# A change to a kernel

A Trainium2 kernel in raw Bass. Each change is traced through the code before it is run; then its result is given, and at the end why.

## The inputs

From the reference program:

~~~python
D_MODEL = 1024
BATCH = 1
SEQ = 256
DEPTH = 1
ATTN_HEADS = 8
ATTN_KV_HEADS = 2
ATTN_HEAD_DIM = 128
IDX_HEADS = 4
IDX_HEAD_DIM = 64
TOPK_MAX = 256
Q_BLOCK = 128
ROPE_THETA = 500000.0
ROPE_FRACTION = 4
SSD_EXPAND = 2
SSD_D_INNER = SSD_EXPAND * D_MODEL
SSD_HEAD_DIM = 64
SSD_HEADS = SSD_D_INNER // SSD_HEAD_DIM
SSD_GROUPS = 4
SSD_STATE = 128
SSD_CONV = 4
SSD_CHUNK = 128
SSD_CONV_CH = SSD_D_INNER + 2 * SSD_GROUPS * SSD_STATE
MEM_LEN = 256
MEM_HEADS = 4
MEM_HEAD_DIM = D_MODEL // MEM_HEADS
PEER_HEADS = 8
PEER_N_KEYS = 128
PEER_N_EXPERTS = PEER_N_KEYS * PEER_N_KEYS
PEER_KEY_DIM = 128
PEER_TOPK = 16
PEER_TOKEN_BLOCK = 128
N_BRANCHES = 2
EPS = 1e-6
IN_SPLIT_SIZES = (
    ATTN_HEADS * ATTN_HEAD_DIM,
    ATTN_KV_HEADS * ATTN_HEAD_DIM,
    ATTN_KV_HEADS * ATTN_HEAD_DIM,
    IDX_HEADS * IDX_HEAD_DIM,
    IDX_HEAD_DIM,
    IDX_HEADS,
    SSD_D_INNER,
    SSD_CONV_CH,
    SSD_HEADS,
    N_BRANCHES * D_MODEL,
)
GRID_W = 64
CTX_LEN = 256
def setup_inputs(seed=0):
    out = dict(first_inputs(seed))
    for name, value in second_inputs(seed + 1).items():
        if name != "x":
            out[name + "_2"] = value
    return out
def setup_inputs(seed=0):
    import zlib
    import numpy as np
    out = dict(_drawn_inputs(seed))
    spreads = {}
    factors = {'d_skip': 4.212,
     'ssd_norm_g': 3.249,
     'norm_cross_g': 7.531,
     'norm_mem_g': 6.914,
     'norm_ffn_g': 21.568,
     'norm_final_g': 7.733,
     'ctx_2': 47.303,
     'c_ctx_2': 30.348,
     'hg_norm_2': 11.442,
     'sgu_norm_g_2': 9.429,
     'sgu_norm_b_2': 50.197,
     'b_spatial_2': 10.561,
     'conv_b_2': 35.52,
     'norm_ffn_2': 5.251}
    for name, (base, spread) in spreads.items():
        noise = np.random.default_rng([zlib.crc32(name.encode()), seed]).standard_normal(out[name].shape)
        drawn = base * np.exp(spread * noise) if base else spread * noise
        out[name] = __import__('jax').numpy.asarray(drawn.astype(out[name].dtype))
    for name, factor in factors.items():
        out[name] = (out[name] * factor).astype(out[name].dtype)
    return out
~~~

## The kernel

This version passes the check below. Parts that the changes do not touch are left out, as marked.

~~~python
from contextlib import ExitStack
import itertools
import numpy as np
import concourse.bass as bass
from concourse import mybir
P = 128
T = 256
TT = T // P
D = 1024
KC = D // P
EPS = 1e-6
TWO_PI = [6.28125, float(np.float32(2 * np.pi - 6.28125) // 2**-20 * 2**-20), 0.0]
# ... lines 13 to 19 left out
SH, SP_, SG, SN = 32, 64, 4, 128
# ... lines 21 to 153 left out
def plan_banks():
# ... lines 155 to 200 left out
    groups = [(c, g) for c in range(TT) for g in range(SG)]
# ... lines 202 to 204 left out
    for k in range(len(groups) + 1):
# ... lines 206 to 219 left out
        if k >= 1:
            c, g = groups[k - 1]
            turn("yd", c, g)
# ... lines 223 to 361 left out
    def by(self, ins, n=1):
# ... lines 363 to 370 left out
def build(nc, A):
    B = plan_banks()
    with ExitStack() as ctx:
# ... lines 374 to 388 left out
        arena = sb("arena", [P, 32768])
        scratch = sb("scratch", [P, 2048])
        hres = sb("residual", [P, TT, D])
# ... lines 392 to 432 left out
        in_mem = sem("mem_loaded")
# ... lines 434 to 439 left out
        names = """norm_sq norm_ms norm_root xn_ready act_ready rope_ready xbc_ready attn_masked attn_exp
            attn_prob dt_abs dt_l adt_ready acs_ready acs_exp seg_exp m_ready adtb_ready xdtd_ready
            y_ready mem_v merged_ready cl_ready cprob gate_sc gate_exp idx_ready onehot_ready
# ... lines 443 to 447 left out
            a3_lo_ready x3_hi_ready x3_lo_ready hi_ready hi_used lo_ready ffn_lo_ready ffn_down_lo_ready
            x1_hi_ready x1_lo_ready x2_hi_ready x2_lo_ready rest_ready column_ready square_made
            slots_negated gated_made hidden_ready hidden_made summed""".split()
        S = {n: sem(n) for n in names}
        def C(name):
            o, w = CONST[name]
            return const[:, o:o + w]
        def col(name):
            o, w = COLS[name]
            return cols[:, o:o + w]
        def row(name):
            o, w = ROWS[name]
            return rows[:, o:o + w]
        def area(off, *dims):
            n = int(np.prod(dims))
            assert off + n <= 32768, (off, dims)
            v = arena[:, off:off + n]
            if len(dims) == 1:
                return v
            names_ = "abcd"[:len(dims)]
            return v.rearrange(f"p ({' '.join(names_)}) -> p {' '.join(names_)}",
                               **{k: d for k, d in zip(names_[1:], dims[1:])})
        def raw(e):
            if e < F0:
                g = SPLIT_IN_RING[e]
                return ring[:, g % RING, :], ring_loaded[g % RING], 16 * (g // RING + 1)
            r = e - F0
            return FR[:, r % FRING, :], ffn_loaded[r % FRING], 16 * (r // FRING + 1)
        def rest_count(e):
            early, late = E0["merge"], E0["cross_q"]
            if e < early:
                return S["rest_ready"], e + 1
            if e < late:
                return S["lo_ready"], e - early + 1
            if e < UD:
                return S["rest_ready"], e - (late - early) + 1
            return S["lo_ready"], e - UD + (late - early) + 1
        def bank(name):
            return ps[:, B.at[name][0], :]
        def claim(name, turn=None):
            b, n = B.at[name]
            if turn is not None:
                nc.tensor.wait_ge(bank_free[b], turn * B.per[name] + (n - 1))
            elif n > 1:
                nc.tensor.wait_ge(bank_free[b], n - 1)
            return ps[:, b, :]
        def filled(ins, name):
            ins.then_inc(bank_full[B.at[name][0]], 1)
        def arrived(eng, name, turn=None):
            b, n = B.at[name]
            eng.wait_ge(bank_full[b], n if turn is None else turn * B.per[name] + n)
            return ps[:, b, :]
        def freed(eng, name, turn=None):
            b, n = B.at[name]
            eng.wait_ge(bank_free[b], n if turn is None else turn * B.per[name] + n)
        def free(ins, name):
            ins.then_inc(bank_free[B.at[name][0]], 1)
        TOK = area(0, TT, 2048)
        XBC = area(4096, 24, T)
        ZT = area(10240, TT, 2048)
        GT = area(14336, 16, T)
        QT = area(18432, 8, T)
        KT = area(20480, 2, T)
        IQT = area(20992, 2, T)
        IKT = area(21504, T)
        IKD = area(21760, TT, P)
        RELU = area(22016, 4, 2, T)
        SC = area(24064, 4, T)
        LG = [area(25088, 8, P), area(26112, 8, T)]
        PT = area(28160, 2, 8, P)
        ROPE = area(32256, 2, TT, 24)
        ROPET = area(22016, 5, 96)
        RT = area(22656, 2, TT * 160)
        XS = area(18432, TT, 2048)
        YT_ = area(22528, TT, 2048)
        BTOK = area(0, SG, P)
        EM = area(26624, 2, 8, P)
        ADTB = scratch[:, :].rearrange("p (b h l) -> p b h l", b=2, h=8)
        CBM = area(28672, TT, SG, P)
        XDTD = area(4096, 2048)
        STATE = area(6144, SG, 512)
        YT = area(4096, 16, T)
        MT = area(30208, KC, T)
        SQUARES = area(29184, D)
        MEMX = area(2048, TT, D)
        MKT = area(18432, KC, T)
        MV = area(20480, TT, D)
        MG = area(26624, KC, T)
        CQT = area(8192, KC, T)
        CL = [area(0, 4, T), area(1024, 4, T)]
        CPT = area(2048, 2, 4, T)
        ADS1 = area(2048, 2, 512)
        COT = area(10240, KC, T)
        QPT = area(0, 16, T)
        SK = area(4096, TT, 16, P)
        SK2 = area(8192, 16, P)
        CAND = area(10240, PH, 256)
        CAND2 = area(12288, PH, 256)
        ADA = arena[0:2, 0:2048].rearrange("p (b n) -> p b n", b=4)
        OH = area(14336, 2048)
        TOPV = area(16384, 16, PTOP)
        TOPI = area(16640, 16, PTOP)
        TOPIF = area(16896, 16, PTOP)
        SCV = area(17152, PH, PTOP)
        SCI = area(17280, PH, PTOP)
        CIA = area(17408, 2, P)
        CIAF = area(17664, 2, P)
        EAB = area(31744, TT, 3, P)
        SMX = area(18304, TT, PH)
        KEYS = area(18432, 16, P)
        CX = area(22528, TT, D)
        CXT = area(6144, KC, T)
        CPJ = area(24576, TT, 1536)
        CLF = area(27648, TT, 1024)
        CKK = area(29696, TT, 1024)
        WT = area(0, P, T)
        FR = area(0, FRING, 1024)
        PJ = area(6144, TT, 3584)
        LF = area(13312, TT, 1024)
        K2 = area(15360, TT, 1024)
        K2T = area(17408, 2, HH, T)
        Q2T = area(19456, HH, T)
        ZQ = [area(20480, HH, 8, P), area(0, HH, 8, P)]
        SM = [area(28160, HH, P), small[:, 512:1024].rearrange("p (h n) -> p h n", h=HH)]
        ZP = [area(28672, 2, HH, P), area(16384, 2, HH, P)]
        ADS = area(24576, 3, 512)
        HS = area(29696, 2, HH, P)
        LEV = area(30720, 15, P)
        GSPAN = scratch[:, :].rearrange("p (d n) -> p d n", d=2)
        SQO = area(20480, TT, 512)
        SQV = area(22528, TT, 512)
        T512 = area(22528, 4, 512)
        GB = area(24576, 2, D)
        GBD = area(22528, 2, KC, P)
        FIN1 = small[:, 0:D]
        R2 = area(4096, N_ROWS2)
        FIN2 = area(30720, D)
        CV = area(17408, 2, T)
        GE = area(19456, 2, T)
        HF = area(20480, T)
        WSP = small[:, 0:512].rearrange("p (h n) -> p h n", h=HH)
        smx = sb("softmax_stats", [P, TT, 4, 8])
        warmed = sb("warmed", [P, 16])
        c2s = sb("silu_of_conditions", [P, KC, 2])
        gst = sb("mixer_stats", [P, 4, 2, TT, HH])
        lo = lambda a, b: small[:, a:b]
        DT = lo(0, 64).rearrange("p (c h) -> p c h", c=TT)
        DTS = lo(64, 128).rearrange("p (c h) -> p c h", c=TT)
        DTL = lo(128, 192).rearrange("p (c h) -> p c h", c=TT)
        ADT = lo(256, 320).rearrange("p (c h) -> p c h", c=TT)
        ACS = lo(320, 448).rearrange("p (c h) -> p c h", c=4)
        EAC = lo(448, 512).rearrange("p (c h) -> p c h", c=TT)
        DTE = lo(544, 576)
        NEGA = lo(576, 608)
        IW = lo(608, 616).rearrange("p (c h) -> p c h", c=TT)
        ident = C("ident")
        XN = scratch[:, :].rearrange("p (t d) -> p t d", t=TT)
        ROWHOT = scratch[:, 0:1024].rearrange("p (u v n) -> p u v n", u=2, v=4)
        COLUMN = column_onehots
        AT = [column_onehots[:, :, :, :].rearrange("p u v n -> p (u v n)").rearrange("p (h t) -> p h t", h=4),
              slots[:, :, :]]
        ADA_EARLY = [h0[0:2, b].rearrange("p h n -> p (h n)") for b in range(2)]
        UNITS = small[:, :].rearrange("p (s t) -> p s t", s=4)
        UNITS_IN = scratch[:, 1024:2048].rearrange("p (s t) -> p s t", s=4)
        GATED = slots
        by_level = lambda ap: ap.rearrange("p (l n) -> p l n", l=7)
        ZK = [[by_level(area(24576 + 896 * h, 896)) for h in range(HH)],
# ... lines 615 to 691 left out
        def _(pool):
# ... lines 693 to 704 left out
            def adt_rows(k):
                c, g = k // SG, k % SG
                if k > 1:
                    arrived(pool, ("row", (k - 2) // SG, (k - 2) % SG, 1))
# ... lines 709 to 722 left out
            for k in range(2, TT * SG):
# ... lines 724 to 780 left out
        def _(pe):
# ... lines 782 to 919 left out
            def keys_and_queries():
                pe.wait_ge(S["xbc_ready"], 8)
                transposes(("BTr",), [XBC[:, 16 + g, 0:P] for g in range(SG)])
                for c in range(TT):
                    b = claim(("cb", c))
                    for g in range(SG):
# ... lines 926 to 968 left out
            groups = [(c, g) for c in range(TT) for g in range(SG)]
            for k in range(len(groups) + 1):
# ... lines 971 to 986 left out
                if k >= 1:
# ... lines 988 to 993 left out
                    b = claim(("yd", c, g))
# ... lines 995 to 998 left out
                    filled(ins, ("yd", c, g))
# ... lines 1000 to 1010 left out
            for t in range(TT):
                pe.wait_ge(S["xn_ready"], 2 * TT + t + 1)
                for q in range(4):
                    transposes(("yTr", t, q), [YT_[:, t, hsl(4 * q + k)] for k in range(4)])
# ... lines 1015 to 1295 left out
        def _(act):
# ... lines 1297 to 1364 left out
            def evacuate_z(b):
                for t in range(TT):
                    evacuate(("z", b, t), ZT[:, t, b * 512:(b + 1) * 512], f=ACT.Silu)
# ... lines 1368 to 1383 left out
                    evacuate(("qTr", t, h), QT[:, 4 * h:4 * h + 4, tsl(t)], src=quarters)
            evacuate(("kTr",), KT.rearrange("p k t -> p (k t)"))
            evacuate(("iqTr",), IQT.rearrange("p k t -> p (k t)"))
            evacuate(("ikTr",), IKT, src=lambda b: b[:, 0:T])
            act.wait_ge(S["dt_abs"], 1)
            func(NEGA, row("a_log"), ACT.Exp).then_inc(S["neg_a"], 1)
            step(func(DTS, DTS, ACT.Exp, scale=-1.0))
            func(DTL, DTS, ACT.Ln, bias=1.0).then_inc(S["dt_l"], 1)
            for t in range(TT):
                for r in range(2):
                    evacuate(("idx", t, r), RELU[:, 2 * t + r], f=ACT.Relu, scale=IDH ** -0.5, src=halves)
            with act.Fori(0, 2) as i:
                for j in range(8):
                    split_high(E0["in_gate"] + j + 2, i)
                    evacuate(("gate", j), GT[:, i * 8 + j, :], i, f=ACT.Sigmoid, src=lambda b: b[:, 0:T])
            def attention_exp(t):
                act.wait_ge(S["attn_masked"], t + 1)
                for h in range(QH):
                    ins = func(LG[t][:, h, :], LG[t][:, h, :], ACT.Exp, bias=smx[:, t, 1, h:h + 1],
                               scale=DH ** -0.5, accum_out=smx[:, t, 2, h:h + 1])
                ins.then_inc(S["attn_exp"], 1)
            x0 = E0["in_xbc"]
            split_high(x0 + 2)
            warm(ACT.Exp)
            attention_exp(0)
            split_high(x0 + 3)
            split_high(x0 + 4)
            attention_exp(1)
            act.wait_ge(S["acs_ready"], 1)
            step(func(EAC.rearrange("p c h -> p (c h)"), lo(320, 384), ACT.Exp))
            func(DTE, DTE, ACT.Exp).then_inc(S["acs_exp"], 1)
            split_high(x0 + 5)
            def probabilities(t):
                for n in range(2 * (t + 1)):
                    s, h = n // 2, 4 * (n % 2)
                    if t == 1 and n == 0:
                        arrived(act, ("oT", 0, 1))
                    evacuate(("PTr", t, n), PT[:, s, h:h + 4, :], src=quarters)
            def attended(t):
                for kv in range(KVH):
                    evacuate(("oT", t, kv), AT[kv][:, :, tsl(t)], src=quarters)
            for n in range(24):
                if n + 6 <= 24:
                    split_high(x0 + n + 6)
                freed(act, ("xbc", n))
                c = X_ORDER[n]
                func(XBC[:, c, :], XBC[:, c, :], ACT.Silu).then_inc(S["xbc_ready"], 1)
                if n == 1:
                    probabilities(0)
                if n == 2:
                    attended(0)
                if n == 3:
                    probabilities(1)
                if n == 4:
                    attended(1)
                if n == 9:
                    evacuate(("BTr",), BTOK.rearrange("p g n -> p (g n)"))
                if n == 13:
                    norm(1, lambda t: MEMX[:, t, :], lambda t: SQUARES, lambda t: act.wait_ge(in_mem, 16 * TT))
            warm(ACT.Exp)
            for k in range(TT * SG):
                for half in range(2):
                    freed(act, ("row", k // SG, k % SG, half))
                func(EM[:, k % 2], EM[:, k % 2], ACT.Exp).then_inc(S["seg_exp"], 1)
                if k == 0:
                    high_quarters("mT", m_hi, lambda n: freed(act, ("mT", n // 2, n % 2)), "m_hi_ready", MT)
                if 1 <= k <= SG:
                    evacuate(("st", k - 1), STATE[:, k - 1, :])
                if k == 4:
                    modulation_turned(0, 0)
                if k in (3, 7):
                    modulation_rows(0, k // 4)
            modulation_turned(0, 1)
            split_high(E0["mem_k"] + 1)
            def ssd_squares(t):
                act.wait_ge(S["y_ready"], t + 1)
                if t == 1:
                    act.wait_ge(S["norm_sq"], 5)
                func(EM[:, :, :, :].rearrange("p u h l -> p (u h l)"), YT_[:, t, :], ACT.Square,
                     accum_out=stat[:, 0, 2, t:t + 1]).then_inc(S["norm_sq"], 1)
# ... lines 1464 to 1472 stand in the diff
                high_quarter(m - 2, y_hi, YT, lambda n: freed(act, ("yTr", n // 4, n % 4)), "y_hi_ready", 4)
                if m == 2:
                    for kv in range(KVH):
                        func(at_hi[:, 4 * kv:4 * kv + 4, :], AT[kv], ACT.Copy).then_inc(S["at_hi_ready"], 1)
                if m % 4 == 1:
                    for t in range(TT):
                        evacuate(("mv", m // 4 - 1, t), MV[:, t, (m // 4 - 1) * 512:(m // 4) * 512])
            def merged_high(n):
                act.wait_ge(S["merged_ready"], n + 1)
                func(mg_hi[:, n, :], MG[:, n, :], ACT.Copy).then_inc(S["mg_hi_ready"], 1)
            for m in range(2, 26):
                split_high(E0["merge"] + m)
                if m % 3 == 2 and m > 2:
                    merged_high(m // 3 - 1)
            merged_high(7)
            for m in range(2, 9):
                split_high(E0["w_out"] + m)
            norm(3, lambda t: hres[:, t, :], lambda t: XN[:, t, :], lambda t: [freed(act, ("wo", b, t)) for b in range(2)])
            modulation_rows(0, 2)
            high_quarters("a2T", a2_hi, lambda n: freed(act, ("a2T", n // 2, n % 2)), "a2_hi_ready")
            modulation_rows(0, 3)
            for j in range(2, 4):
                modulation_turned(0, j)
            split_high(E0["cross_q"] + 1)
            for n in range(8):
                if n < 7:
                    split_high(E0["cross_q"] + n + 2)
                evacuate(("cq", n), CQT[:, n, :], src=lambda b: b[:, 0:T])
                if n == 0:
                    act.wait_ge(in_ctx, 16 * TT)
                if n < TT:
                    func(XN[:, n, :], CX[:, n, :], ACT.Square, accum_out=stat[:, 0, 4, n:n + 1]).then_inc(S["norm_sq"], 1)
                if n == 3:
                    norm_root(4)
            column_sums(("ad1", "sums"), 16, 8)
            warm(ACT.Exp)
            for t in range(TT):
                act.wait_ge(S["cl_ready"], t + 1)
                for p in range(2):
                    b = arrived(act, ("cl", t, p))
                    for c in range(2):
                        h = 2 * p + c
                        ins = func(CL[t][:, h, :], b[:, c * T:(c + 1) * T], ACT.Exp, bias=smx[:, t, 1, h:h + 1],
                                   scale=MD ** -0.5, accum_out=smx[:, t, 2, h:h + 1])
                    free(ins, ("cl", t, p))
            def evacuate_ctx(b):
                for t in range(TT):
                    evacuate(("cp", b, t), CPJ[:, t, b * 512:(b + 1) * 512])
            evacuate_ctx(0)
            for t in range(TT):
                for m in range(TT):
                    evacuate(("cP", t, m), CPT[:, m, :, tsl(t)], src=quarters)
            for h in range(MH):
                b = halves(arrived(act, ("co", h)))
                func(COT[:, 2 * h:2 * h + 2, :], b, ACT.Copy)
                ins = func(co_hi[:, 2 * h:2 * h + 2, :], b, ACT.Copy)
                ins.then_inc(S["co_hi_ready"], 1)
            for m in range(1, 9):
                split_high(E0["cross_out"] + m)
            norm(5, lambda t: hres[:, t, :], lambda t: XN[:, t, :], lambda t: [freed(act, ("cw", b, t)) for b in range(2)])
            evacuate_ctx(1)
            act.wait_ge(S["y_seeded"], 1)
            high_quarters("a3T", a3_hi, lambda n: freed(act, ("a3T", n // 2, n % 2)), "a3_hi_ready")
            evacuate_ctx(2)
            split_high(E0["peer_q"] + 1)
            for n in range(16):
                split_high(E0["peer_q"] + n + 2)
                evacuate(("pq", n % 8), QPT[:, n, :], n // 8, src=lambda b: b[:, 0:T])
                if n == 1:
                    act.wait_ge(S["ctx_abs"], 1)
                if n in (1, 2):
                    ins = func(CLF[:, n - 1, :], CLF[:, n - 1, :], ACT.Exp, scale=-1.0)
                    ins.then_inc(S["ctx_e"], 1)
                if n in (3, 4):
                    act.wait_ge(S["ctx_e"], n - 2)
                    func(CLF[:, n - 3, :], CLF[:, n - 3, :], ACT.Ln, bias=1.0).then_inc(S["ctx_l"], 1)
                if n == 8:
                    act.wait_ge(S["ctx_nk"], 1)
                if n in (8, 9):
                    func(CKK[:, n - 8, :], CKK[:, n - 8, :], ACT.Exp, scale=-1.0).then_inc(S["ctx_k"], 1)
# ... lines 1553 to 1703 left out
        def _(dve):
# ... lines 1705 to 1707 left out
            def signal(ins, name, wait=None):
                ins.then_inc(S[name], 1)
                if wait is not None:
                    dve.wait_ge(S[name], wait)
            def scale_rows(n, width, x, out, gain=None):
                dve.wait_ge(S["norm_sq"], 2 * n + 2)
                signal(ts(stat[:, 1, n, :], stat[:, 0, n, :], 1.0 / width, EPS, ALU.mult, ALU.add), "norm_ms")
                dve.wait_ge(S["norm_root"], n + 1)
                step(V.reciprocal(stat[:, 3, n, :], stat[:, 2, n, :]))
                for t in range(TT):
                    if gain is None:
                        signal(ts(out(t), x(t), stat[:, 3, n, t:t + 1], None, ALU.mult), "xn_ready")
                    else:
                        signal(stt(out(t), x(t), stat[:, 3, n, t:t + 1], gain, ALU.mult, ALU.mult), "xn_ready")
            def features(name, out, gain, shift=None, chunks=2):
                for t in range(TT):
                    for h in range(chunks):
# ... lines 1725 to 1727 left out
                        if shift is not None:
                            freed(dve, (name, t, h))
                            signal(tt(o, o, bc(shift[:, 4 * h:4 * h + 4], 2, P), ALU.add), "act_ready")
            dve.wait_ge(in_const, 64)
            scale_rows(0, D, lambda t: hres[:, t, :], lambda t: XN[:, t, :])
# ... lines 1733 to 1745 left out
            def add_scaled(sec, i, acc):
# ... lines 1747 to 1755 left out
                signal(stt(acc, w[:, 512:1024], c2s[:, 2 * m + 1, 0:1], acc, ALU.mult, ALU.add), "summed")
# ... lines 1757 to 1774 left out
            signal(ins, "rope_arg")
# ... lines 1776 to 1797 left out
            signal(ins, "rope_ready", 1)
            step(tt(DT, TOK[:, :, 1860:1892], bc(row("dt_bias"), 1, TT), ALU.add))
            signal(stt(DTS, DT, -1.0, DT, ALU.mult, ALU.max), "dt_abs")
            dve.wait_ge(S["dt_l"], 1)
            dve.wait_ge(S["neg_a"], 1)
            step(stt(DT, DT, 0.0, DTL, ALU.max, ALU.add))
            signal(stt(ADT, DT, -1.0, bc(NEGA, 1, TT), ALU.mult, ALU.mult), "adt_ready", 1)
            best = [smx[:, 0, 0, :], smx[:, 1, 0, :]]
            for t in range(TT):
                w = P * (t + 1)
                sc, left = SC[:, 2 * t, 0:w], SC[:, 2 * t + 1, 0:w]
                for r in range(2):
                    freed(dve, ("idx", t, r))
                step(ts(sc, RELU[:, 2 * t, 0, 0:w], IW[:, t, 0:1], None, ALU.mult))
                for h in range(1, IH):
                    step(stt(sc, RELU[:, 2 * t + h % 2, h // 2, 0:w], IW[:, t, h:h + 1], sc, ALU.mult, ALU.add))
                step(tt(sc[:, w - P:w], sc[:, w - P:w], C("causal"), ALU.add))
                for n in range(TOPK // 8):
                    src = sc if n == 0 else left
                    step(V.max(best[t], src))
                    step(V.match_replace(out=left, in_to_replace=best[t], in_values=src, imm_value=TAKEN))
                step(tt(left, left, sc, ALU.not_equal))
                step(stt(left, sc, -1.0e38, left, ALU.is_gt, ALU.mult))
                step(ts(left, left, -OFF, OFF, ALU.mult, ALU.add))
            for t in range(TT):
                w = P * (t + 1)
                for p in range(4):
                    b = arrived(dve, ("lg", t, p)).rearrange("p (c n) -> p c n", c=2)
                    free(tt(LG[t][:, 2 * p:2 * p + 2, :], b[:, :, 0:w], bc(SC[:, 2 * t + 1, 0:w], 1, 2), ALU.add),
                         ("lg", t, p))
                for p in range(4):
                    freed(dve, ("lg", t, p))
                step(V.tensor_reduce(smx[:, t, 0, :], LG[t], AX.X, ALU.max))
                signal(ts(smx[:, t, 1, :], smx[:, t, 0, :], -(DH ** -0.5), None, ALU.mult), "attn_masked")
            def probabilities(t):
                dve.wait_ge(S["attn_exp"], t + 1)
                step(V.reciprocal(smx[:, t, 3, :], smx[:, t, 2, :]))
                signal(tt(LG[t], LG[t], bc(smx[:, t, 3, :], 2, P * (t + 1)), ALU.mult), "attn_prob")
            b = arrived(dve, ("acs",))
            free(cp(ACS, b[:, 0:128].rearrange("p (c h) -> p c h", c=4)), ("acs",))
            freed(dve, ("acs",))
            signal(tt(DTE, ACS[:, 2, :], ACS[:, 0, :], ALU.subtract), "acs_ready")
            def convolve(n):
                pair = [(("xbc", n + u), X_ORDER[n + u]) for u in range(2)]
                base = step.c.n
                for u, (job, c) in enumerate(pair):
                    ts(XBC[:, c, :], arrived(dve, job)[:, 0:T], col("conv_w")[:, 4 * c + 3:4 * c + 4],
                       col("conv_b")[:, c:c + 1], ALU.mult, ALU.add).then_inc(step.c.sem, 1)
                for m, k in enumerate((2, 1)):
                    for u, (job, c) in enumerate(pair):
                        o, b = XBC[:, c, :], bank(job)
                        dve.wait_ge(step.c.sem, base + 2 * m + u + 1)
                        stt(o[:, 3 - k:T], b[:, 0:T - 3 + k], col("conv_w")[:, 4 * c + k:4 * c + k + 1], o[:, 3 - k:T],
                            ALU.mult, ALU.add).then_inc(step.c.sem, 1)
                for u, (job, c) in enumerate(pair):
                    o, b = XBC[:, c, :], bank(job)
                    dve.wait_ge(step.c.sem, base + 4 + u + 1)
                    free(stt(o[:, 3:T], b[:, 0:T - 3], col("conv_w")[:, 4 * c:4 * c + 1], o[:, 3:T], ALU.mult, ALU.add),
                         job)
                step.c.n += 6
            def ssd_inputs(q):
                qs, heads = slice(512 * q, 512 * (q + 1)), slice(8 * q, 8 * q + 8)
                for t in range(TT):
                    b = by_head(arrived(dve, ("xsTr", t, q)))
                    tt(by_head(XS[:, t, qs]), b, bc(DT[:, t, heads], 2, SP_), ALU.mult)
                    free(tt(by_head(YT_[:, t, qs]), b, bc(row("d_skip")[:, heads], 2, SP_), ALU.mult), ("xsTr", t, q))
                for t in range(TT):
                    freed(dve, ("xsTr", t, q))
                if q == 0:
                    dve.wait_ge(S["acs_exp"], 1)
                signal(tt(by_head(XDTD[:, qs]), by_head(XS[:, 0, qs]), bc(DTE[:, heads], 2, SP_), ALU.mult), "xdtd_ready")
            def masked_products():
                for kv in range(KVH):
                    arrived(dve, ("oT", 1, kv))
                for c in range(TT):
                    b = arrived(dve, ("cb", c)).rearrange("p (g l) -> p g l", g=SG)
                    free(tt(CBM[:, c], b, bc(C("upto"), 1, SG), ALU.mult), ("cb", c))
                    freed(dve, ("cb", c))
            convolve(0)
            probabilities(0)
            convolve(2)
# ... lines 1879 to 1890 stand in the diff
                    c, g = k // SG, k % SG
                    for half in range(2):
                        b = arrived(dve, ("row", c, g, half))
                        for j in range(4):
                            h = 8 * g + 4 * half + j
                            ins = ts(EM[:, k % 2, 4 * half + j, :], b[:, hsl(j)], ACS[:, c, h:h + 1], 0.0,
# ... lines 1897 to 1902 stand in the diff
                if k == 3:
                    rest_quarters(m_hi, m_lo, "m_hi_ready", "m_lo_ready", MT)
                if k >= 1:
                    c, g = (k - 1) // SG, (k - 1) % SG
                    gs = slice(g * 512, (g + 1) * 512)
                    if c == 0:
                        b = arrived(dve, ("yd", c, g))
                        free(tt(YT_[:, 0, gs], YT_[:, 0, gs], b, ALU.add), ("yd", c, g))
                    else:
                        b = arrived(dve, ("yo", g))
                        free(tt(by_head(XDTD[:, gs]), by_head(b), bc(EAC[:, 1, 8 * g:8 * g + 8], 2, SP_), ALU.mult),
                             ("yo", g))
                        freed(dve, ("yo", g))
# ... lines 1916 to 1932 stand in the diff
                dve.wait_ge(S["at_hi_ready"], kv + 1)
                half = slice(4 * kv, 4 * kv + 4)
                tt(at_lo[:, half, :], AT[kv], at_hi[:, half, :], ALU.subtract).then_inc(S["at_lo_ready"], 1)
            rest_quarters(y_hi, y_lo, "y_hi_ready", "y_lo_ready", YT, 4)
            def merged_rest(n):
                dve.wait_ge(S["mg_hi_ready"], n + 1)
                tt(mg_lo[:, n, :], MG[:, n, :], mg_hi[:, n, :], ALU.subtract).then_inc(S["mg_lo_ready"], 1)
            for j in range(8):
                freed(dve, ("gate", j), 1)
            m0 = E0["merge"]
            split_rest(m0, "lo_ready")
            for n in range(8):
                part = area(28672 + T * (n % 2), T)
                split_rest(m0 + 3 * n + 1, "lo_ready")
                add_scaled("ada1", 4 * (n % 2) + n // 2, ADS1[:, n % 2, :])
                free(tt(part, GT[:, n, :], arrived(dve, ("ma", n))[:, 0:T], ALU.mult), ("ma", n))
                split_rest(m0 + 3 * n + 2, "lo_ready")
                split_rest(m0 + 3 * n + 3, "lo_ready")
                free(tt(MG[:, n, :], GT[:, 8 + n, :], arrived(dve, ("ms", n))[:, 0:T], ALU.mult), ("ms", n))
                freed(dve, ("ma", n))
                freed(dve, ("ms", n))
                signal(tt(MG[:, n, :], MG[:, n, :], part, ALU.add), "merged_ready")
                if n:
                    merged_rest(n - 1)
            merged_rest(7)
            for e in range(E0["w_out"] + 1, E0["cross_q"]):
                split_rest(e, "lo_ready")
            def add_residual(name):
                for b in range(2):
                    for t in range(TT):
                        h = hres[:, t, b * 512:(b + 1) * 512]
                        free(tt(h, h, arrived(dve, (name, b, t)), ALU.add), (name, b, t))
                for b in range(2):
                    for t in range(TT):
                        freed(dve, (name, b, t))
            add_residual("wo")
            scale_rows(3, D, lambda t: hres[:, t, :], lambda t: XN[:, t, :])
            features("a2T", actT, col("g_cross"))
            rest_quarters(a2_hi, a2_lo, "a2_hi_ready", "a2_lo_ready")
            freed(dve, ("ad0", "turned", 3))
            step(tt(mods[:, 0:16, :], mods[:, 0:16, :], bc(col("b_ada")[:, 0:16], 2, 2), ALU.add))
            stt(modsb[:, 0:8], mods[:, 8:16, 0], 1.0, col("g_mix2"), ALU.add, ALU.mult)
            stt(modsb[:, 8:16], mods[:, 8:16, 1], 1.0, col("g_mix2"), ALU.add, ALU.mult)
            cp(modsb[:, 40:48], mods[:, 0:8, 0])
            step(cp(modsb[:, 48:56], mods[:, 0:8, 1]))
            scale_rows(4, D, lambda t: CX[:, t, :], lambda t: XN[:, t, :])
            for t in range(TT):
                for p in range(2):
                    b = arrived(dve, ("cl", t, p)).rearrange("p (c n) -> p c n", c=2)
                    ins = V.tensor_reduce(smx[:, t, 0, 2 * p:2 * p + 2], b, AX.X, ALU.max)
                step(ins)
                signal(ts(smx[:, t, 1, 0:4], smx[:, t, 0, 0:4], -(MD ** -0.5), None, ALU.mult), "cl_ready")
            features("cT", CXT, modsb[:, 8:16], modsb[:, 48:56])
            for t in range(TT):
                for p in range(2):
                    freed(dve, ("cl", t, p))
                step(V.reciprocal(smx[:, t, 3, 0:4], smx[:, t, 2, 0:4]))
                signal(tt(CL[t], CL[t], bc(smx[:, t, 3, 0:4], 2, T), ALU.mult), "cprob")
            for h in range(MH):
                dve.wait_ge(S["co_hi_ready"], h + 1)
                c = slice(2 * h, 2 * h + 2)
                free(tt(co_lo[:, c, :], COT[:, c, :], co_hi[:, c, :], ALU.subtract), ("co", h))
            add_residual("cw")
            scale_rows(5, D, lambda t: hres[:, t, :], lambda t: XN[:, t, :])
            features("a3T", actT, col("g_ffn"))
            rest_quarters(a3_hi, a3_lo, "a3_hi_ready", "a3_lo_ready")
            def top16(groups, src, work, val, idx):
                for g in groups:
                    ins = V.max(val(g)[:, 0:8], src(g))
                step(ins)
                for g in groups:
                    V.max_index(idx(g)[:, 0:8], val(g)[:, 0:8], src(g))
                    ins = V.match_replace(out=work(g), in_to_replace=val(g)[:, 0:8], in_values=src(g),
                                          imm_value=TAKEN)
                step(ins)
                for g in groups:
                    ins = V.max(val(g)[:, 8:16], work(g))
                step(ins)
                for g in groups:
                    ins = V.max_index(idx(g)[:, 8:16], val(g)[:, 8:16], work(g))
# ... lines 2013 to 2039 left out
            def gate_scores(t):
                g3 = EAB[:, t, 2, :].rearrange("p (h k) -> p h k", h=PH)
                signal(tt(g3, SCV, bc(SCV[:, :, 0], 2, PTOP), ALU.subtract), "gate_sc")
            def gates(t):
# ... lines 2044 to 2047 left out
                signal(tt(g3, g3, bc(SMX[:, t, :], 2, PTOP), ALU.mult), "idx_ready")
            def gate_logs(f, lf, nk, names, logs=1):
                signal(stt(lf, f, -1.0, f, ALU.mult, ALU.max), names[0])
                dve.wait_ge(S[names[1]], logs)
                signal(stt(nk, f, 0.0, lf, ALU.max, ALU.add), names[2])
                signal(stt(lf, f, 0.0, lf, ALU.min, ALU.subtract), names[3], 1)
# ... lines 2054 to 2062 left out
            signal(tt(CKK, CKK, CEX, ALU.mult), "ctx_kd")
# ... lines 2064 to 2117 left out
            scale_rows(6, D, lambda t: hres[:, t, :], lambda t: hres[:, t, :], FIN1)
            scale_rows(7, D, lambda t: hres[:, t, :], lambda t: XN[:, t, :])
# ... lines 2120 to 2143 left out
            signal(ts(gst[:, 1, 1], gst[:, 0, 1], 1.0 / P, EPS, ALU.mult, ALU.add), "v_ms")
# ... lines 2145 to 2152 left out
            signal(tt(VV, VV, bc(R2[:, 1024:1536], 1, TT), ALU.add), "v_ready")
# ... lines 2154 to 2156 left out
            signal(stt(LF, gate, -1.0, gate, ALU.mult, ALU.max), "g_abs")
            in2_rests(15, 19)
            dve.wait_ge(S["g_l"], 1)
            signal(stt(K2, gate, 0.0, LF, ALU.max, ALU.add), "g_nk")
            in2_rests(19, 20)
            signal(stt(LF, gate, 0.0, LF, ALU.min, ALU.subtract), "g_logf")
# ... lines 2163 to 2172 left out
            for d in range(2):
                freed(dve, ("as", d))
                signal(tt(KD[:, d, :], KD[:, d, :], K2[:, d, d * 512:(d + 1) * 512], ALU.mult), "g_kd")
# ... lines 2176 to 2187 left out
            signal(tt(KS, K2T[:, 0], K2T[:, 1], ALU.add), "g_H")
# ... lines 2189 to 2192 left out
            def scaled_spans(t, d):
# ... lines 2194 to 2202 left out
                signal(ins, "z_made")
# ... lines 2204 to 2226 left out
            signal(tt(GBD[:, 1], bc(ident, 1, KC), bc(mods[:, 40:48, 0], 2, P), ALU.mult), "gdiag")
# ... lines 2228 to 2232 left out
            signal(ts(gst[:, 1, 0], gst[:, 0, 0], 1.0 / P, EPS, ALU.mult, ALU.add), "o_ms")
# ... lines 2234 to 2236 left out
            signal(tt(O, O, bc(R2[:, 0:512], 1, TT), ALU.mult), "rows_used", 1)
            for t in range(TT):
                signal(tt(O[:, t, :], O[:, t, :], PJ[:, t, 2048:2560], ALU.mult), "oc_ready")
            signal(V.memset(ZEROS, 0.0), "zeros_ready")
            for r in range(4):
                freed(dve, ("gb", r))
            def add_gated(name, g, done, order):
                for n, (b, t) in enumerate(order):
# ... lines 2245 to 2248 left out
                    signal(tt(hres[:, t, s], hres[:, t, s], T512[:, n, :], ALU.add), done)
                dve.wait_ge(S[done], 4)
            add_gated("w2", 0, "x3_ready", [(b, t) for b in range(2) for t in range(TT)])
            scale_rows(8, D, lambda t: hres[:, t, :], lambda t: XN[:, t, :])
# ... lines 2253 to 2297 left out
            scale_rows(9, D, lambda t: hres[:, t, :], lambda t: XN[:, t, :])
            dve.wait_ge(in_second, 5 * 16)
            for t in range(TT):
                dve.wait_ge(S["xn_ready"], 9 * TT + t + 1)
                signal(tt(XN[:, t, :], XN[:, t, :], FIN2, ALU.mult), "out_ready")
# ... lines 2303 to 2343 left out
def kernel(**inputs):
# ... lines 2345 to 2350 left out
    tok = np.concatenate([q, k, iq, ik, v, iw, dt, np.zeros((D, 2048 - 1892), np.float32)], axis=1)
# ... lines 2352 to 2398 left out
    aps["out"] = nc.dram_tensor("out", [1, T, D], F32, kind="ExternalOutput").ap()
# ... lines 2400 to 2402 left out
~~~

## The check

Each version is built for the chip and then run in the instruction-level simulator with its race detector on. The run must end, and the outputs must be finite and agree with the reference within bounds. A version can fail by a data race, a semaphore race, a deadlock, NaN or inf, wrong values, a read of memory that it has not written, or a refusal by the build. The simulator fills memory that was never written with NaN and refuses most reads of bytes that still belong to an earlier tile. The race detector takes semaphore waits and drains, with what follows from them, as order. Queue order serves between TensorE's matmuls and transposes, except in the row-tile case below; on another engine it does not order a compute instruction's write after an earlier compute instruction's read, whatever the distance. It also counts as data races, when nothing orders them, two engines on one PSUM bank and 32-partition quadrant, reads included; two matmuls from different row tiles of one tiling mode into one bank and quadrant; and two Pool instructions in which different Q7 cores both read or both write the same 16 partitions, the cores being counted from each operand's start partition. A wait on an engine's compute instruction covers its earlier compute instructions. Most reads of SBUF or PSUM bytes last written under another tensor's name are refused, padding included.

## Change 1, to the kernel above

~~~diff
--- before.py
+++ after.py
@@ -1464,9 +1464,9 @@
             for n in range(8):
                 split_high(E0["mem_k"] + n + 2)
                 evacuate(("mk", n), MKT[:, n, :], src=lambda b: b[:, 0:T])
-                if n in (0, 1):
-                    ssd_squares(n)
-                if n == 2:
+                if n in (1, 2):
+                    ssd_squares(n - 1)
+                if n == 3:
                     norm_root(2)
             for m in range(2, 10):
                 split_high(E0["mem_v"] + m)
@@ -1879,12 +1879,12 @@
             probabilities(1)
             for n in range(4, 24, 2):
                 convolve(n)
+                if n == 14:
+                    masked_products()
                 if n == 16:
+                    ssd_inputs(0)
+                if n == 18:
                     scale_rows(1, D, lambda t: MEMX[:, t, :], lambda t: MEMX[:, t, :])
-                    masked_products()
-                    ssd_inputs(0)
-                if n == 20:
-                    ssd_inputs(1)
             n_groups = TT * SG
             for k in range(n_groups + 1):
                 if k < n_groups:
@@ -1897,6 +1897,7 @@
                                      ALU.subtract, ALU.min)
                         free(ins, ("row", c, g, half))
                 if k == 0:
+                    ssd_inputs(1)
                     features("mT", MT, col("g_mem"))
                 if k in (1, 2):
                     ssd_inputs(k + 1)
@@ -1916,17 +1917,21 @@
                         step(tt(YT_[:, 1, gs], YT_[:, 1, gs], XDTD[:, gs], ALU.add))
                         b = arrived(dve, ("yd", c, g))
                         free(tt(YT_[:, 1, gs], YT_[:, 1, gs], b, ALU.add), ("yd", c, g))
+                if k == SG:
+                    for b in range(4):
+                        for t in range(TT):
+                            freed(dve, ("z", b, t))
+                if k > SG:
+                    for t in range(TT):
+                        if t == 1:
+                            freed(dve, ("yd", 1, g))
+                        ins = tt(YT_[:, t, gs], YT_[:, t, gs], ZT[:, t, gs], ALU.mult)
+                        if k == n_groups:
+                            signal(ins, "y_ready")
                 if k < n_groups:
                     c, g = k // SG, k % SG
                     dve.wait_ge(S["seg_exp"], k + 1)
                     signal(tt(EM[:, k % 2], EM[:, k % 2], bc(CBM[:, c, g, :], 1, 8), ALU.mult), "m_ready")
-            for b in range(4):
-                for t in range(TT):
-                    freed(dve, ("z", b, t))
-            for g in range(SG):
-                freed(dve, ("yd", 1, g))
-            for t in range(TT):
-                signal(tt(YT_[:, t, :], YT_[:, t, :], ZT[:, t, :], ALU.mult), "y_ready")
             scale_rows(2, SD, lambda t: YT_[:, t, :], lambda t: YT_[:, t, :])
             features("yTr", YT, col("g_ssd"), chunks=4)
             for kv in range(KVH):
~~~

### Trace

1. Inventory, in diff order.
 - ACT, mem_k loop: `ssd_squares(0)` and `ssd_squares(1)` move from trips n = 0, 1 to n = 1, 2, and `norm_root(2)` moves from n = 2 to n = 3. They touch EM, YT_, stat, `y_ready` and `norm_sq`.
 - DVE, convolve loop: `masked_products()` moves from after `convolve(16)` to after `convolve(14)`. `ssd_inputs(0)` stays at n = 16, `scale_rows(1)` moves to n = 18, and `ssd_inputs(1)` leaves the loop. They touch CBM, MEMX, XS, YT_, XDTD and the banks of cb and xsTr.
 - DVE, group loop: `ssd_inputs(1)` now runs at k = 0, before `features("mT", ...)`.
 - DVE, group loop: the `z` waits go to k = 4, and the product with ZT goes to k = 5..8, one 512-column group at a time. `y_ready` is signalled only at k = 8.
 - DVE, after the loop: the `z` waits, the four `yd` waits and the two whole-row products are removed.

2. ACT hunk. `ssd_squares(t)` waits for `y_ready` ≥ t+1, and at t = 1 also for `norm_sq` ≥ 5. Earlier norm_sq counts are 2 from norm 0 and 2 from norm 1, so 4, and square t = 0 makes 5. `scale_rows(2)` waits for 2·2+2 = 6 and `norm_root` ≥ 3. The later trips still supply both. The move only delays them, since the mk evacuation does not depend on y_ready in any printed line.

3. The gated product, first trip. At k = 5, c = 1 and g = 0. DVE has just run `freed(dve, ("yo", g))`, a `step` on YT_[:,1,gs], and the `yd` add for t = 1.
 Is YT_[:,0,0:512], last written at k = 1 by the `yd` (0,0) add, settled? The wait on `("yo", 0)` names a later DVE compute instruction, and a wait on a compute instruction covers the earlier compute instructions on its engine. The t = 1 product is guarded by `if t == 1: freed(dve, ("yd", 1, g))`. Its read after write is closed.

4. Middle and last trips of the product. At k = 6 and 7 the same waits hold with g = 1, 2. At k = 8, g = 3, the t = 0 product increments y_ready to 1, then t = 1 to 2. ACT's wait for 1 covers the earlier DVE products of row 0, and its wait for 2 covers those of row 1.
 ACT's square overwrites all of EM. Could TensorE still be reading EM for group (1,3)? DVE passed `arrived(dve, ("yd", c, g))` before that add, and the signalled product comes later, so the matmul that reads EM has completed. The EM writes by DVE are earlier still. Closed.

5. The removed block. Its waits were eight `z` frees and four `yd` frees. The z waits reappear at k == SG, before the first ZT read at k = 5. ACT's `evacuate_z` is defined near the start of its stream; its calls are not printed, but none appears in the printed later ACT stream. The four yd waits reappear inside the t loop. Nothing is lost.

6. `ssd_inputs(1)` at k = 0. It waits for the xsTr (t,1) banks, after DVE has consumed row (0,0,half). If a row bank shared a turn with xsTr (t,1), the claim could form a cycle. The bank plan and the PE lines for this (971 to 986) are left out, so no verdict rests here. Its XDTD write, 4608..5120, lies over XBC channels 2 and 3 (4096+2·256 = 4608). Channels 2 and 3 belong to the x part, and the xsTr arrivals precede the write.

7. `masked_products()` at n = 14. It writes CBM = area(28672, 2, 4, 128), which is 1024 columns, 28672..29696; c = 1 is 29184..29696. Which other views hold those columns?
 - PT = area(28160, 2, 8, 128) is 28160..30208. The reads of PT are over, by `arrived(dve, ("oT", 1, kv))`.
 - SQUARES = area(29184, D) is 29184..30208. It covers exactly the c = 1 half of CBM.

8. Who writes SQUARES at this time? ACT at trip n = 13: `norm(1, lambda t: MEMX[:, t, :], lambda t: SQUARES, lambda t: act.wait_ge(in_mem, 16 * TT))`. The body of `norm` is not printed. Its arguments are input, output, wait, as in `norm(3, ...)` with hres, XN and the wo waits, so the squares of each t go to SQUARES and feed `norm_sq`.
 Before the change, DVE ran `scale_rows(1, ...)` first, which does `dve.wait_ge(S["norm_sq"], 2 * n + 2)`, a wait for 4. That wait ordered both SQUARES writes before the CBM writes. Now the wait comes at n = 18, after CBM has been written at n = 14.

9. Does another chain put ACT's trip 13 before the CBM writes? DVE passes these waits first.
 - `convolve(14)` waits for banks xbc 14 and 15. Their high halves are `split_high(x0 + n + 6)`, so x0+15 is made at ACT trip n = 9, before n = 13.
 - `arrived(("oT", 1, kv))` follows the probabilities, which ACT evacuates at n = 3.
 - `arrived(("cb", c))` follows TensorE's `pe.wait_ge(S["xbc_ready"], 8)`, satisfied by trip n = 7. BTr is evacuated at n = 9.
 Only an xbc_ready count of 15 or more, or a norm_sq count, would imply that trip 13's squares are over. No printed wait in this path asks for either. Lines 926 to 968 of TensorE are left out and could order cb later, but nothing printed shows that.

10. The opposite order. Could DVE's CBM write come before ACT's squares by a wait? ACT trip 13 waits for `freed(act, ("xbc", n))` with n = 13, which `convolve(12)` gives, and for `in_mem`. Neither covers instructions after `convolve(14)`. An order that way would also leave squares of MEMX in CBM for c = 1, so it would give wrong products rather than a correct kernel.

11. The other readers. CBM[:, 1] is read by DVE at k = 4..7. It was protected by a same-engine wait on cb, which does nothing about ACT's write. SQUARES itself is never read, so the overlap is a write against a write on 128 partitions and 512 columns, from ACT and DVE.
 The Trainium skill's page on the architecture says that the engines run in parallel and synchronize only through semaphores, so nothing implicit separates the two.

12. The moved scale_rows(1) itself still has its norm_sq and norm_root waits, and ACT reaches norm 1 at n = 13 without needing anything that DVE does after `convolve(12)`. Likely no deadlock arises from it.

13. Weighing. The gated product and the delayed squares close. The k = 0 placement of ssd_inputs(1) depends on unseen bank turns. The firm fault is that CBM c = 1 and SQUARES share columns 29184..29696 and that the norm_sq wait which separated the two writers now follows the CBM write. The forecast is a data race between ACT's norm 1 squares and DVE's masked products; wrong values would be the consequence if the squares landed last.

Verdict before the run: it fails with a data race (chance of passing: 7 in 100).

### Result

The version failed with a data race.

~~~text
RaceCondition: Single-core race (core 0)
WRITE(arena) without proper synchronization with prior op WRITE(arena) which is DVE instruction #193, but this WRITE is only synchronized with DVE instructions through #183.
Prior Instruction I-10542 : DVE TensorTensor wait:S[bank_full2]>=11 out=[dt.float32@arena_set+29184:[[32768, 128], [1, 512]]] in=[dt.float32@banks_set+1024:[[4096, 128], [1, 512]], dt.float32@const_set+128:[[936, 128], [0, 4], [1, 128]]] op=AluOpType.mult  update:S[bank_free2]++1
Current Instruction I-8596 : ACT Activation wait:S[mem_loaded]>=32 out=[dt.float32@arena_set+29184:[[32768, 128], [1, 1024]], dt.float32@stat_set+2:[[80, 128], [1, 1]]] in=[dt.float32@arena_set+2048:[[32768, 128], [1, 1024]], 0, 1, 0] func=ActivationFunctionType.Square  update:S[norm_sq]++1
~~~

## Trying a fix

Steps 7 to 9 found it: DVE #193 is the c = 1 product of `masked_products()` at column 29184, and ACT's `Square` with `norm_sq` and `mem_loaded` >= 32 is norm 1 writing SQUARES there. The repair must restore the count of 4 before CBM.

~~~diff
--- before.py
+++ after.py
@@ -1881,4 +1881,5 @@
                 convolve(n)
                 if n == 14:
+                    dve.wait_ge(S["norm_sq"], 2 * TT)
                     masked_products()
                 if n == 16:
~~~

Norms 0 and 1 each add 2 to `norm_sq`, so 4 puts both SQUARES writes before CBM. ACT's trip 13 needs xbc 13, freed by `convolve(12)`, and `split_high(x0 + 19)`. The old order reached xbc 17 without the cb frees, so a cycle there is unlikely, though the weight slots are left out. The larger risk is the bank order of `ssd_inputs(1)` against the row banks at k = 0, which the race may have hidden. Chance of passing: 70 in 100.

The patched version passed the check.

The run confirms that the wait closes the race without a deadlock, and that `ssd_inputs(1)` at k = 0 passes in the simulator; the patched version was not run on a chip. It cures the fault but gives up overlap: the c = 0 product waits too, though SQUARES misses its columns. "The repair must restore the count of 4" is too strong: SQUARES on columns free at that time would also do.

## Why change 1 failed

The rule that decides the case comes from the skill's architecture page: engines synchronize only through semaphores. Before the change, the wait inside `scale_rows(1)` ordered these two writes. A chip could be harmed too: squares landing after the product would replace the c = 1 mask products that DVE reads at k = 4..7 (not run).

The trace in hindsight. Steps 7 to 9 decided it: the column overlap, the lost `norm_sq` wait, and the search for another order. One statement is too strong.

Step 9: "Only an xbc_ready count of 15 or more, or a norm_sq count". A wait on any later ACT compute instruction's increment would also imply it.

The message settles step 9's doubt over the left-out TensorE lines: nothing there orders the pair. Step 8 read the role of `norm`'s arguments by analogy, and the message's Square into 29184 confirms it. The patched version settles, in the simulator, step 6's doubt about bank turns at k = 0.

To carry over. When a call is moved ahead of another on the same engine, list the waits inside the call it overtakes, and check every arena view sharing its output columns for a writer on another engine that only those waits ordered, even a throwaway output such as SQUARES.
